# A change to a kernel

A Trainium2 kernel in raw Bass. Each change is traced through the code before it is run; then its result is given, and at the end why.

## The inputs

From the reference program:

~~~python
D_MODEL = 1024
BATCH = 1
SEQ = 512
DEPTH = 2
N_META = 16
BLOCK = 128
N_FRONT = BLOCK - N_META
ROPE_THETA = 500000.0
ROT_FRAC_DIV = 4
EPS = 1e-6
NEG_INF = -1e30
D_FF = 2816
DIFF_HEADS = 4
DIFF_HEAD_DIM = 64
DIFF_V_DIM = 2 * DIFF_HEAD_DIM
DIFF_EPS = 1e-5
MLA_HEADS = 4
MLA_NOPE = 128
MLA_ROPE = 64
MLA_V = 128
MLA_Q_RANK = 256
MLA_KV_RANK = 256
SWA_HEADS = 16
SWA_KV_HEADS = 2
SWA_GROUP = SWA_HEADS // SWA_KV_HEADS
SWA_HEAD_DIM = 64
WINDOW = 128
N_EVEN = (DEPTH + 1) // 2
N_ODD = DEPTH // 2
DIFF_QK_COLS = DIFF_HEADS * 2 * DIFF_HEAD_DIM
DIFF_V_COLS = DIFF_HEADS * DIFF_V_DIM
AB_SPLITS = (DIFF_QK_COLS,
             2 * DIFF_QK_COLS,
             2 * DIFF_QK_COLS + DIFF_V_COLS,
             2 * DIFF_QK_COLS + DIFF_V_COLS + MLA_Q_RANK,
             2 * DIFF_QK_COLS + DIFF_V_COLS + MLA_Q_RANK + MLA_KV_RANK)
AB_IN_COLS = AB_SPLITS[-1] + MLA_ROPE
AB_OUT_COLS = DIFF_V_COLS + MLA_HEADS * MLA_V
SWA_Q_COLS = SWA_HEADS * SWA_HEAD_DIM
~~~

The reference program's inputs, by name, type and shape:

~~~text
x: float32 [1, 512, 1024]
meta_tokens: float32 [16, 1024]
ffn1_norm: float32 [2, 1024]
ffn1_w_gate: float32 [2, 1024, 2816]
ffn1_w_up: float32 [2, 1024, 2816]
ffn1_w_down: float32 [2, 2816, 1024]
mix_norm: float32 [2, 1024]
ab_w_in: float32 [1, 1024, 2112]
diff_lambda_q1: float32 [1, 64]
diff_lambda_k1: float32 [1, 64]
diff_lambda_q2: float32 [1, 64]
diff_lambda_k2: float32 [1, 64]
diff_subln: float32 [1, 128]
mla_q_norm: float32 [1, 256]
mla_w_uq: float32 [1, 256, 768]
mla_kv_norm: float32 [1, 256]
mla_w_ukv: float32 [1, 256, 1024]
ab_w_out: float32 [1, 1024, 1024]
swa_w_qkv: float32 [1, 1024, 1280]
swa_b_qkv: float32 [1, 1280]
swa_sinks: float32 [1, 16]
swa_w_out: float32 [1, 1024, 1024]
swa_b_out: float32 [1, 1024]
ffn2_norm: float32 [2, 1024]
ffn2_w_gate: float32 [2, 1024, 2816]
ffn2_w_up: float32 [2, 1024, 2816]
ffn2_w_down: float32 [2, 2816, 1024]
final_norm: float32 [1024]
~~~

## The kernel

This version passes the check below. Parts that the changes do not touch are left out, as marked.

~~~python
from contextlib import ExitStack
import numpy as np
import concourse.bass as bass
from concourse import mybir
F32 = mybir.dt.float32
F32R = mybir.dt.float32r
BF16 = mybir.dt.bfloat16
ACT = mybir.ActivationFunctionType
ALU = mybir.AluOpType
AX = mybir.AxisListType
P = 128
D = 1024
KD = D // P
META = 16
SEQ = 512
T = META + SEQ
HALF_T = T // 2
F = 2816
FH = F // P // 2
# ... lines 20 to 25 left out
SH, SD = 16, 64
KT_MAX = FH
ZEROED = {"ab": 8, "late": 12, "swa": 16}
TILE_START = [0] + [META + P * i for i in range(4)]
# ... lines 30 to 35 left out
N_ROW = 4 * 64 + SH
# ... lines 37 to 45 left out
    def ps(self, pair):
        return pair[:, 0:len(self.chunks), 0:self.width]
    def sb(self, row):
        return row[:, self.first:T].rearrange("p (c n) -> p c n", c=len(self.chunks))
    def ps_at(self, pair, token, n):
        bank = (token - self.first) // self.width
        col = (token - self.first) % self.width
        return pair[:, bank, col:col + n]
ALL = Span(0)
OUT = Span(META)
class Tile:
    def __init__(self, kind, dst, index=0, k=KD, src="x", bias=None):
        self.kind, self.dst, self.index = kind, dst, index
        self.k, self.src, self.bias = k, src, bias
        self.jobs = []
        self.beats = None
class Item:
    def __init__(self, kind, i, hd, g, p):
        self.kind, self.i, self.hd, self.g, self.p = kind, i, hd, g, p
# ... lines 65 to 73 left out
        self.width = META + P * i if i else P
        self.chunks = ([(0, 0, self.width)] if self.width <= 512 else
                       [(c, c * HALF_T, HALF_T) for c in range(2)])
def ab_units():
    units = [[Tile("low_rank", "craw", i)] for i in range(4)]
    units += [[Tile("rope_m", "kr")]]
    uq = [Tile("plain", "mqn", i, 2, "cq") for i in range(4)]
    uq += [Tile("rope_m", "mqr", i, 2, "cq") for i in range(2)]
    ukv = [Tile("plain", "mkn", i, 2, "ckv") for i in range(4)]
    ukv += [Tile("value", "mv", i, 2, "ckv") for i in range(4)]
    units += [uq[0:3], uq[3:6], ukv[0:4], ukv[4:8]]
# ... lines 85 to 97 stand in the diff
    if which == "ab":
        for kind, g0 in (("mla", 0), ("diff", 5)):
            items += [Item(kind, i, hd, g0 + hd, i - 1) for hd in range(4) for i in range(1, 5)]
            items += [Item(kind, 0, hd, g0 + 4, hd) for hd in range(4)]
# ... lines 102 to 104 left out
def beats_of(items):
    beats = [{} for _ in range(len(items) + 6)]
    for it in items:
# ... lines 108 to 119 left out
        for step, beat in steps.items():
            assert step not in beats[beat]
            beats[beat][step] = it
    while not beats[-1]:
        beats.pop()
# ... lines 125 to 131 stand in the diff
        for k, n in zip(ks, tiles_each):
            at["o"] += n
            unit_k.append(k)
            unit_last.append(at["o"] - 1)
        stages.append(st)
# ... lines 137 to 144 left out
        st.update(last=True, norm=at["norm"], sq0=at["sq"])
        at["sq"] += KD
    def ffn(n, span):
        at["gated"] = 2 * FH * (n + 1)
        for half in range(2):
            first = half == 0
            units("gu", [KD] * 2 * FH, [1] * 2 * FH, w0=(2 * n + half) * 2 * FH, f0=(2 * n + half) * FH,
                  norm=at["norm"], span=span, stats=stats(span, at["sq"]) if first else None)
            st = units("dn", [FH] * KD, [1] * KD, k=FH, span=span, scale=0.5, weights="dn",
                       w0=(2 * n + half) * KD, act_lo=(2 * n + half + 1) * FH, last=False)
        splits_h(st)
    def projections(which, its_units):
        st = units("proj", [sum(t.k for t in ts) for ts in its_units], [len(ts) for ts in its_units],
                   which=which, units=its_units, norm=at["norm"], act_lo=at["gated"], stats=stats(ALL, at["sq"]))
        flat = [t for ts in its_units for t in ts]
# ... lines 160 to 164 left out
        for n, t in enumerate(flat):
# ... lines 166 to 170 left out
            if t.kind == "low_rank":
                at["sq"] += 1
                at["low"] += 1
                t.sq, t.low = at["sq"], at["low"]
                if t.index % 2:
                    t.jobs.append(("columns", at["a"], at["sq"]))
                    at["a"] += 1
# ... lines 178 to 185 stand in the diff
        tiles = {(t.dst, t.index): t for t in flat}
        items = attention_items(which)
        in_pair = [None, None]
        for m, it in enumerate(items):
# ... lines 190 to 208 left out
                it.after = None, tiles["dk", it.hd], tiles["dv", it.hd]
            elif it.kind == "swa" and it.i == 1:
                it.after = None, tiles["sq", it.hd], tiles["sv", 0]
            it.before = [items[m - k] if m >= k else None for k in range(5)]
        att["g"] = items[-1].g + 1
        st.update(flat=flat, items=items, beats=beats_of(items), groups=att["g"])
    def out_projection(weights, span, bias):
        st = units("dn", [KD] * KD, [1] * KD, k=KD, span=span, scale=1.0, bias=bias,
                   weights=weights, w0=0, act_lo=None, o_lo=att["g"])
        splits_h(st)
    def overlap(early, shared):
        proj, dn = stages[-2:]
# ... lines 221 to 237 left out
    stages.append(dict(kind="final", stats=stats(OUT, at["sq"])))
    return stages, unit_k, unit_last
def build(nc, x_t, w_gu, w_dn, w_ab, w_uq, w_ukv, w_abo, w_swa, w_swo, params, row, consts,
          tables, masks, out):
    stages, unit_k, unit_last = plan()
    ab, swa = (st for st in stages if st["kind"] == "proj")
    stats_of_ab = ab["stats"]["r"]
    ctx = ExitStack()
    with ctx:
        cursor = [(nc.sbuf_base + 31) // 32 * 32]
        def place(name, shape, dt, at=None):
            n = int(np.prod(shape[1:])) * (2 if dt == BF16 else 4)
            offset = cursor[0] if at is None else at
            if at is None:
                cursor[0] = (offset + n + 31) // 32 * 32
            return nc.alloc_sbuf_tensor_at(name, shape, dt, offset=offset)
        ROW = T * 4
# ... lines 255 to 260 left out
        act_lo = place("act_lo", [P, FH, T], F32R)
        raw = place("raw", [P, 2, KT_MAX * P], F32)
        w_hi = place("w_hi", [P, 2, KT_MAX * P], F32R)
        w_lo = place("w_lo", [P, 2, KT_MAX * P], F32R)
        at_square = cursor[0]
        square = place("square", [P, T], F32)
# ... lines 267 to 280 stand in the diff
        row_sum = place("row_sum", [P, 2, 8], F32)
        inv_sum = place("inv_sum", [P, 2, 8], F32)
        coef = place("coef", [P, 2], F32)
        sink_s = place("sink_s", [P, 8], F32)
        sink_e = place("sink_e", [P, 8], F32)
        neg_sink = place("neg_sink", [P, 16], F32)
# ... lines 287 to 294 stand in the diff
        pt_ab = place("pt_ab", [P, 2, 5 * P], F32, cursor[0] - 2 * ROW)
        cursor[0] += 2 * 5 * P * 4 - 2 * ROW
        cos_p, sin_p, cos_m, sin_m = (tab[:, i, :] for i in range(4))
        at_att = cursor[0]
# ... lines 299 to 305 left out
        kr = [(att[3], att[8])]
        first_squares = att[4:12]
        dq = att[0:3] + att[15:16]
        dk = [(att[i], att[i + 1]) for i in (4, 6, 9, 11)]
        dv = place("dv", [P, 5, 512], F32, at_att + 19 * ROW)
        mv = place("mv", [P, 5, 512], F32, at_att + 19 * ROW + 10240)
        sq = place("sq", [P, 8, T], F32, at_att)
        sq = [sq[:, i, :] for i in range(8)]
        sk = [place("sk", [P, T], F32, at_att + 8 * ROW)]
# ... lines 315 to 317 left out
        sk_win = place("sk_win", [P, 2, 4, 2 * P + META], F32, at_att + 9 * ROW + 29 * P * 4)
        dest = {"dq": dq, "dk": dk, "kr": kr, "mqn": mqn, "mqr": mqr, "mkn": mkn, "dv": dv,
                "mv": mv, "sq": sq, "sk": sk, "sv": sv}
        craw = place("craw", [P, 4, T], F32, at_act + 4 * ROW)
        pre = place("pre", [P, T], F32, at_act + 8 * ROW)
        turned = place("turned", [P, T], F32, at_act + 9 * ROW)
# ... lines 324 to 333 left out
        tiles_ps = [ctx.enter_context(nc.psum_tensor(f"tile{i}", [P, 2, 512], F32)) for i in range(2)]
        aux_ps = [ctx.enter_context(nc.psum_tensor(f"aux{i}", [P, 2, 512], F32)) for i in range(2)]
# ... lines 336 to 340 left out
        def sem(name):
            return ctx.enter_context(nc.semaphore(name))
        consts_in, tables_in, params_in = sem("consts_in"), sem("tables_in"), sem("params_in")
        h_in = [sem(f"h_in{i}") for i in range(4)]
        landed = [sem("landed0"), sem("landed1")]
        hi_ready = sem("hi_ready")
        lo_ready = sem("lo_ready")
        tile_full = sem("tile_full")
        tile_out = sem("tile_out")
        aux_full = sem("aux_full")
        aux_out = sem("aux_out")
# ... lines 352 to 360 left out
        act_lo_ready = sem("act_lo_ready")
        lam_ready = sem("lam_ready")
        lam_exp = sem("lam_exp")
# ... lines 364 to 369 stand in the diff
        exp_done = sem("exp_done")
        mix_ready = sem("mix_ready")
        pt_full = sem("pt_full")
# ... lines 373 to 384 left out
        zeroed = sem("zeroed")
# ... lines 386 to 391 left out
        def _(sp):
            sp.dma_start(raw[:, 0, 0:KD * P], w_gu[0, :, :]).then_inc(landed[0], 16)
            sp.dma_start(par[:, :], params).then_inc(params_in, 16)
            for part in range(4):
                ks = slice(part * KD // 4, (part + 1) * KD // 4)
                sp.dma_start(h[:, ks, :], x_t[:, ks, :]).then_inc(h_in[part], 16)
# ... lines 398 to 404 stand in the diff
                with sp.Fori(first, last) as i:
                    for c in range(2):
                        sp.wait_ge(lo_ready, i * 2 + (u0 + c - 1))
# ... lines 408 to 429 stand in the diff
            sp.wait_ge(stored, 16 * KD)
        @block.tensor
        def _(pe):
            def product(pair, span, blk, slot, x_hi, x_lo, start, stop):
                wh = w_hi[:, slot, blk * P:(blk + 1) * P]
                wl = w_lo[:, slot, blk * P:(blk + 1) * P]
                for n, (w, x) in enumerate(((wh, x_hi), (wh, x_lo), (wl, x_hi))):
                    for bank, t0 in span.chunks:
                        mm = pe.matmul(pair[:, bank, 0:span.width], w, x[:, t0:t0 + span.width],
                                       start=start and n == 0, stop=stop and n == 2)
                return mm
            def stats_columns(a, span, sq_done):
                pe.wait_ge(summed, sq_done)
                if a >= 2:
                    pe.wait_ge(aux_out, a - 1)
                for j, t0 in enumerate(span.stat_starts):
                    mm = pe.matmul(aux_ps[a % 2][:, 0, j:j + 1], square_sum[:, t0:t0 + P], one_col,
                                   start=True, stop=True)
                mm.then_inc(aux_full, 1)
            def stats_spread(a, span, r):
                pe.wait_ge(rstd_ready, r + 1)
                if a >= 2:
                    pe.wait_ge(aux_out, a - 1)
                for j, t0 in enumerate(span.stat_starts):
                    mm = pe.matmul(span.ps_at(aux_ps[a % 2], t0, P),
                                   rstd[:, j:j + 1].to_broadcast([P, P]), ident, start=True, stop=True)
                mm.then_inc(aux_full, 1)
            def gate_up(st):
                u0, o0, span, norm, s = st["u0"], st["o0"], st["span"], st["norm"], st["stats"]
                first = 0
                if s:
                    for c in range(2):
                        pe.wait_ge(lo_ready, u0 + c + 1)
                        if o0 + c >= 2:
                            pe.wait_ge(tile_out, o0 + c - 1)
                        for k in range(KD):
                            if c == 0:
                                pe.wait_ge(xg_lo_ready, KD * norm + k + 1)
                            mm = product(tiles_ps[(o0 + c) % 2], span, k, (u0 + c) % 2,
                                         xg_hi[:, k, :], xg_lo[:, k, :], k == 0, k == KD - 1)
                            if c == 1 and k == KD // 2:
                                stats_spread(s["a"] + 1, span, s["r"])
# ... lines 472 to 478 stand in the diff
                    for c in range(2):
                        pe.wait_ge(lo_ready, f * 2 + (u0 + c + 1))
                        pe.wait_ge(tile_out, f * 2 + (o0 + c - 1))
                        for k in range(KD):
                            mm = product(tiles_ps[(o0 + c) % 2], span, k, (u0 + c) % 2,
                                         xg_hi[:, k, :], xg_lo[:, k, :], k == 0, k == KD - 1)
                        mm.then_inc(tile_full, 1)
            def down(st):
                u0, o0, span, nk = st["u0"], st["o0"], st["span"], st["k"]
                if st["act_lo"]:
                    pe.wait_ge(act_lo_ready, st["act_lo"] - 1)
                else:
                    pe.wait_ge(o_lo, st["o_lo"])
                    rest = [k for k in range(nk) if k not in st["early"]]
                    for c in range(2):
                        for k in rest:
                            mm = product(tiles_ps[(o0 + c) % 2], span, k, (u0 + c) % 2,
                                         act_hi[:, k, :], act_lo[:, k, :], False, k == rest[-1])
                        mm.then_inc(tile_full, 1)
                with pe.Fori(0 if st["act_lo"] else 1, KD // 2) as i:
                    for c in range(2):
                        pe.wait_ge(lo_ready, i * 2 + (u0 + c + 1))
                        pe.wait_ge(tile_out, i * 2 + (o0 + c - 1))
                        for k in range(nk):
                            if k == nk - 1 and c == 0 and st["act_lo"]:
                                pe.wait_ge(act_lo_ready, st["act_lo"])
                            mm = product(tiles_ps[(o0 + c) % 2], span, k, (u0 + c) % 2,
                                         act_hi[:, k, :], act_lo[:, k, :], k == 0, k == nk - 1)
                        mm.then_inc(tile_full, 1)
            def early_blocks(proj, blocks):
                st = proj["out"]
                for c, k in blocks:
                    if k == st["early"][0]:
                        pe.wait_ge(lo_ready, st["u0"] + c + 1)
# ... lines 513 to 519 stand in the diff
                            act_hi[:, k, :], act_lo[:, k, :], k == st["early"][0], False)
            def auxiliary(jobs, pair=None):
                for what, a, of in jobs:
                    if what == "columns":
                        stats_columns(a, ALL, of)
                    elif what == "spread":
                        stats_spread(a, ALL, of)
                    else:
                        if of.bias is None:
                            pe.wait_ge(tile_out, of.o + 1)
                        else:
                            pe.wait_ge(biased, of.biased)
# ... lines 532 to 540 stand in the diff
                                pe.transpose(to[:, 0, (j - 1) * P:j * P],
                                             pre[:, TILE_START[j]:TILE_START[j] + P], ident)
                            mm = pe.transpose(to[:, 1, 0:P], pre[:, 0:P], ident)
                        mm.then_inc(aux_full, 1)
            def scores(it):
                q0 = TILE_START[it.i]
                if it.after:
                    plain, rope, value = it.after
                    if plain:
                        pe.wait_ge(tile_out, plain.o + 1)
                        pe.wait_ge(aux_out, plain.jobs[0][1] + 1)
                    pe.wait_ge(rope_done, rope.rope)
                    pe.wait_ge(aux_out, value.jobs[0][1] + 1)
                for c, (x, pair, before) in enumerate(it.sets):
# ... lines 555 to 557 left out
                    if it.kind == "swa":
                        lo = 0 if it.i > 1 else P
# ... lines 560 to 618 left out
            def turn_output(it):
# ... lines 620 to 626 left out
                mm.then_inc(o_turned, 1)
# ... lines 628 to 643 left out
            def projections(st):
                s, beats = st["stats"], iter(st["beats"])
                n = 0
                for at, its_tiles in enumerate(st["units"]):
                    u = st["u0"] + at
                    pe.wait_ge(lo_ready, u + 1)
                    blk = 0
                    for t in its_tiles:
                        if t.beats is None:
                            pe.wait_ge(tile_out, t.o - 1)
# ... lines 654 to 660 stand in the diff
                            src_hi, src_lo, k0 = xg_hi, xg_lo, 0
                        else:
                            src_hi, src_lo, k0 = act_hi, act_lo, 0 if t.src == "cq" else 2
                            pe.wait_ge(low_lo_ready, k0 + 2)
                        for k in range(t.k):
                            if n == 0:
                                pe.wait_ge(xg_lo_ready, KD * st["norm"] + k + 1)
                            mm = product(pair, ALL, blk, u % 2, src_hi[:, k0 + k, :],
# ... lines 669 to 677 left out
                        mm.then_inc(tile_full, 1)
# ... lines 679 to 818 left out
                for at, its_tiles in enumerate(st["units"]):
# ... lines 820 to 846 left out
        def _(dve):
            steps = [0]
            def step(ins):
                steps[0] += 1
                ins.then_inc(vec_step, 1)
                dve.wait_ge(vec_step, steps[0])
# ... lines 853 to 856 left out
            def residual_lo(norm, d, span):
                dve.wait_ge(xg_hi_ready, d + (norm * KD + 1))
                cols = slice(span.first, T)
                dve.scalar_tensor_tensor(
# ... lines 861 to 864 left out
                    op0=ALU.mult, op1=ALU.subtract).then_inc(xg_lo_ready, 1)
            def residual_square(sq0, d, span):
                row = h[:, bass.ds(d, 1), span.first:T].rearrange("p a n -> p (a n)")
                dve.wait_ge(summed, d + sq0)
                dve.tensor_tensor(square[:, span.first:T], row, row, ALU.mult).then_inc(squared, 1)
            def stats_mean(a, span, n_features):
                dve.wait_ge(aux_full, a + 1)
                n = len(span.stat_starts)
                dve.tensor_scalar(mean_sq[:, 0:n], aux_ps[a % 2][:, 0, 0:n], 1.0 / n_features, EPS,
                                  ALU.mult, ALU.add).then_inc(aux_out, 1)
            def stats_take(a, span, dst):
                dve.wait_ge(aux_full, a + 1)
                dve.tensor_copy(span.sb(dst[:, :]), span.ps(aux_ps[a % 2])).then_inc(aux_out, 1)
                dve.wait_ge(aux_out, a + 1)
            split_lo(0, KD)
            dve.wait_ge(params_in, 16)
            for d in range(KD):
                dve.wait_ge(h_in[d // 2], 16)
                residual_lo(0, d, ALL)
                if d:
                    dve.wait_ge(squared, d + 1)
                    so_far = first_squares[0] if d == 1 else square_sum
                    if d > 1:
                        dve.wait_ge(summed, d - 1)
# ... lines 889 to 898 stand in the diff
            ins.then_inc(lam_ready, 1)
            dve.wait_ge(lam_exp, 1)
            step(dve.tensor_tensor(lam[:, 4:5], lam[:, 3:4], lam[:, 2:3], ALU.subtract))
# ... lines 902 to 908 stand in the diff
                if s:
                    stats_mean(s["a"], span, D)
                    stats_take(s["a"] + 1, span, rbc)
                def feature(f, i, ks):
                    pair = [tiles_ps[(o0 + c) % 2] for c in range(2)]
                    dve.wait_ge(tile_full, i * 2 + (o0 + 1))
                    dve.tensor_tensor(span.sb(g_buf[:, :]), span.ps(pair[0]), span.sb(rbc[:, :]), ALU.mult
                                      ).then_inc(tile_out, 1)
                    split_lo(u0 + 2, ks[0], i)
                    dve.wait_ge(tile_full, i * 2 + (o0 + 2))
                    dve.tensor_tensor(span.sb(u_buf[:, :]), span.ps(pair[1]), span.sb(rbc[:, :]), ALU.mult
                                      ).then_inc(tile_out, 1)
                    dve.wait_ge(silu_ready, i + (f0 + 1))
                    dve.wait_ge(tile_out, i * 2 + (o0 + 2))
# ... lines 923 to 933 left out
            def down(st):
                u0, o0, span = st["u0"], st["o0"], st["span"]
                def pair(i, ks):
                    for c in range(2):
                        d = i * 2 + c
                        row = span.sb(h[:, bass.ds(d, 1), :].rearrange("p a n -> p (a n)"))
                        ps = span.ps(tiles_ps[(o0 + c) % 2])
                        dve.wait_ge(tile_full, i * 2 + (o0 + c + 1))
                        if st["weights"] == "dn":
                            ins = dve.scalar_tensor_tensor(out=row, in0=ps, scalar=0.5, in1=row,
                                                           op0=ALU.mult, op1=ALU.add)
                        elif st["bias"]:
                            ins = dve.scalar_tensor_tensor(out=row, in0=ps, scalar=par[:, bass.ds(d + C_BOUT, 1)],
                                                           in1=row, op0=ALU.add, op1=ALU.add)
                        else:
                            ins = dve.tensor_tensor(row, ps, row, ALU.add)
                        ins.then_inc(tile_out, 1)
                        if st["last"]:
                            dve.wait_ge(tile_out, i * 2 + (o0 + c + 1))
# ... lines 953 to 955 left out
                        if st["last"] and st["norm"] < NORMS - 1:
                            residual_lo(st["norm"], d, span)
                if st["act_lo"] is None:
                    dve.wait_ge(lo_ready, u0 + 2)
# ... lines 960 to 965 stand in the diff
                    if what == "columns":
                        stats_mean(a, ALL, 256)
# ... lines 968 to 1003 stand in the diff
                        cols = slice(of.index * P, (of.index + 1) * P)
                        dve.wait_ge(aux_full, a + 1)
                        dve.tensor_copy(dst[0:META, 0, cols], src[0:META, 1, 0:P])
                        dve.tensor_copy(dst[:, 1:5, cols],
                                        src[:, 0, :].rearrange("p (j n) -> p j n", j=4)
                                        ).then_inc(aux_out, 1)
            def maxima(it):
                for c, (x, pair, _) in enumerate(it.sets):
                    slot = scores_ps[pair]
                    dve.wait_ge(scores_full, x + 1)
                    if it.kind == "swa":
                        lo = 0 if it.i > 1 else P
# ... lines 1016 to 1018 left out
                        dve.scalar_tensor_tensor(out=neg_max[:, it.g % 2, k], in0=row_max[:, it.g % 2, k],
                                                 scalar=-it.scale,
                                                 in1=neg_sink[:, 2 * it.hd:2 * it.hd + 2],
                                                 op0=ALU.mult, op1=ALU.min).then_inc(max_ready, 1)
                    else:
                        k = 2 * it.p + c
                        src, axis = ((slot[:, 0, 0:it.width], AX.X) if len(it.chunks) == 1 else
                                     (slot[:, :, 0:HALF_T], AX.XY))
                        step(dve.tensor_reduce(row_max[:, it.g % 2, k:k + 1], src, axis, ALU.max))
                        dve.tensor_scalar(neg_max[:, it.g % 2, k:k + 1], row_max[:, it.g % 2, k:k + 1],
# ... lines 1029 to 1035 stand in the diff
            def combine(it):
                k = 2 * it.p
                dve.wait_ge(exp_done, it.sets[1][0] + 1)
                step(dve.reciprocal(coef[:, 0:1], row_sum[:, it.g % 2, k + 1:k + 2]))
                step(dve.scalar_tensor_tensor(out=coef[:, 1:2], in0=row_sum[:, it.g % 2, k:k + 1],
# ... lines 1041 to 1045 left out
                dve.scalar_tensor_tensor(out=mix[:, it.m % 2, 0:w], in0=e_diff[it.m % 2][1][:, 0:w],
                                         scalar=coef[:, 1:2], in1=e_diff[it.m % 2][0][:, 0:w],
                                         op0=ALU.mult, op1=ALU.add).then_inc(mix_ready, 1)
            def normalise(it):
                sums = row_sum[:, it.g % 2, :]
                if it.kind == "swa":
                    dve.wait_ge(sink_exp, it.hd + 1)
# ... lines 1053 to 1097 left out
            def projections(st):
# ... lines 1099 to 1102 left out
                for at, its_tiles in enumerate(st["units"]):
                    u = st["u0"] + at
                    for t in its_tiles:
# ... lines 1106 to 1109 left out
                        if t.kind in ("rope_p", "rope_m", "value"):
                            dst = pre
                        else:
                            dst = dest[t.dst][t.index]
                        r = rbcs[t.src]
                        if dst is pre and turned_last:
                            dve.wait_ge(rope_done, turned_last)
                        dve.tensor_tensor(ALL.sb(dst[:, :]), ALL.ps(pair), ALL.sb(r[:, :]), ALU.mult
                                          ).then_inc(tile_out, 1)
                        if t.bias is not None:
                            col = C_BQKV + t.bias
                            dve.wait_ge(tile_out, t.o + 1)
                            dve.tensor_scalar(pre[:, :], pre[:, :], par[:, col:col + 1], None, ALU.add
                                              ).then_inc(biased, 1)
                            dve.wait_ge(biased, t.biased)
                        if t.beats and t.beats[1][0]:
                            beat(next(beats))
                        if t is its_tiles[-1] and t.beats is None:
                            split_lo(u + 2, unit_k[u + 2])
                        if t.kind == "low_rank":
                            col = (C_QN, C_QN + 1, C_KVN, C_KVN + 1)[t.index]
                            dve.wait_ge(low_hi_ready, t.low)
                            dve.scalar_tensor_tensor(out=act_lo[:, t.index, :], in0=craw[:, t.index, :],
# ... lines 1133 to 1138 stand in the diff
                            beat(next(beats))
                for steps in beats:
                    beat(steps)
            dve.wait_ge(tables_in, 16)
            for st in stages:
# ... lines 1144 to 1149 left out
                else:
# ... lines 1151 to 1153 left out
                    for d in range(KD):
                        col = (NORMS - 1) * KD + d
                        dve.scalar_tensor_tensor(out=final[:, d, META:T], in0=h[:, d, META:T],
                                                 scalar=par[:, col:col + 1], in1=rbc[:, META:T],
                                                 op0=ALU.mult, op1=ALU.mult).then_inc(final_ready, 1)
        @block.gpsimd
        def _(pool):
# ... lines 1161 to 1177 left out
            def zeros(*rows):
                for row in rows:
                    zero_steps[0] += 1
                    pool.memset(row, 0.0).then_inc(zeroed, 1)
                    pool.wait_ge(zeroed, zero_steps[0])
# ... lines 1183 to 1200 left out
            def projections(st, taken):
                beats = iter(st["beats"])
                for at, its_tiles in enumerate(st["units"]):
                    u = st["u0"] + at
                    for t in its_tiles:
# ... lines 1206 to 1210 left out
                        if t.beats:
                            for _ in t.beats[0]:
                                beat(next(beats))
                            split_lo(u + 2, unit_k[u + 2])
                            for there in t.beats[1]:
                                if there:
                                    beat(next(beats))
# ... lines 1218 to 1224 stand in the diff
                if s:
                    rstd_of(s["a"], s["r"], len(s["span"].stat_starts))
                    taken = s["a"] + 1
                if st["kind"] == "proj":
                    pool.wait_ge(act_lo_ready, st["act_lo"])
# ... lines 1230 to 1234 left out
                if st["kind"] == "dn" and st["last"]:
                    if not st["act_lo"]:
                        pool.wait_ge(o_lo, st["o_lo"])
                    sum_squares(st["sq0"], KD, st["span"], taken)
                elif st["kind"] == "proj":
                    taken = projections(st, taken)
# ... lines 1241 to 1254 stand in the diff
        inv = np.power(f(500000.0), -np.arange(0, width, 2, dtype=f) / f(width)).astype(f)
        ang = pos[:, None] * inv[None, :]
        cos, sin = np.cos(ang).astype(f), np.sin(ang).astype(f)
        for p in range(P):
# ... lines 1259 to 1265 stand in the diff
    masks = np.concatenate([np.eye(P), np.where(k > q, 0.0, MASKED), np.where(k <= q, 0.0, MASKED)],
                           axis=1).astype(mybir.dt.np(BF16))
    return con, tab, masks
def kernel(**inputs):
# ... lines 1270 to 1272 left out
    def units(w):
# ... lines 1274 to 1287 left out
    w_ab = np.concatenate([cut[3], cut[4], cut[5], cut[5]] + by_head, axis=1)
# ... lines 1289 to 1307 left out
    row = np.concatenate([x["diff_lambda_q1"][0], x["diff_lambda_k1"][0], x["diff_lambda_q2"][0],
                          x["diff_lambda_k2"][0], x["swa_sinks"][0].reshape(2, 8).T.reshape(-1)])
    tokens = np.concatenate([x["meta_tokens"], x["x"][0]], axis=0)
    con, tab, masks = shape_constants()
# ... lines 1312 to 1327 left out
~~~

## The check

Each version is built for the chip and then run in the instruction-level simulator with its race detector on. The run must end, and the outputs must be finite and agree with the reference within bounds. A version can fail by a data race, a semaphore race, a deadlock, NaN or inf, wrong values, a read of memory that it has not written, or a refusal by the build. The simulator fills memory that was never written with NaN and refuses most reads of bytes that still belong to an earlier tile.

## Change 1, to the kernel above

~~~diff
--- before.py
+++ after.py
@@ -85,13 +85,16 @@
     for i in range(4):
         units += [[Tile("rope_p", "dq", i)], [Tile("rope_p", "dk", i)], [Tile("value", "dv", i)]]
     for n, unit in enumerate(units[9:]):
-        unit[0].beats = [(), (True, True)] if n == 0 else [(4,), (True, True)] if n < 9 else [(), (True, True)]
+        if unit[0].kind == "value":
+            unit[0].beats = [(4,) if n < 9 else (), (True, True)]
+        else:
+            unit[0].beats = [(3, 6) if 0 < n < 9 else (4,), (True, False)]
     return units
 def swa_units():
     units = [[Tile("rope_p", "sk", bias=0)], [Tile("value", "sv", bias=1)]]
     units += [[Tile("rope_p", "sq", i, bias=2 + i)] for i in range(8)]
     for n, unit in enumerate(units[2:]):
-        unit[0].beats = [(), (False, False)] if n == 0 else [(2, 5), (True, True)]
+        unit[0].beats = [(), (False, False)] if n == 0 else [(2, 4, 6), (True, False)]
     return units
 def attention_items(which):
     items = []
@@ -125,7 +128,7 @@
     return beats
 def plan():
     unit_k, unit_last, stages = [], [], []
-    at = dict(o=0, a=0, r=0, sq=KD, norm=0, rope=0, bias=0, low=0)
+    at = dict(o=0, a=0, r=0, sq=KD, norm=0, rope=0, bias=0, low=0, swap=0)
     att = dict(n=0, x=0, t=0, mix=0, g=0)
     def units(kind, ks, tiles_each, **more):
         st = dict(kind=kind, u0=len(unit_k), o0=at["o"], **more)
@@ -178,8 +181,12 @@
             elif t.kind in ("rope_p", "rope_m"):
                 at["rope"] += 1
                 t.rope = at["rope"]
-                t.jobs.append(("rotate", at["a"], t))
-                at["a"] += 1
+                if t.kind == "rope_m":
+                    t.jobs.append(("rotate", at["a"], t))
+                    at["a"] += 1
+                else:
+                    at["swap"] += 1
+                    t.swap = at["swap"]
             elif t.kind == "value":
                 t.jobs.append(("turn", at["a"], t))
                 at["a"] += 1
@@ -267,14 +274,17 @@
         at_square_sum = cursor[0]
         square_sum = place("square_sum", [P, T], F32)
         rbc = place("rbc", [P, T], F32)
-        con = place("con", [P, 3 * P + 2], F32)
+        con = place("con", [P, 2 * P + 2], F32)
         mask_bf = place("mask_bf", [P, 3 * P], BF16)
         par = place("par", [P, N_PARAMS], F32)
-        rows = place("rows", [P, N_ROW], F32)
+        sinks = place("sinks", [P, SH], F32)
+        at_swapped = cursor[0]
+        swapped = place("swapped", [P, T], F32)
+        lambdas = place("lambdas", [P, 256], F32, at_swapped)
+        lam_prod = place("lam_prod", [P, 64], F32, at_swapped + 1024)
         mean_sq = place("mean_sq", [P, 8], F32)
         rstd = place("rstd", [P, 8], F32)
         lam = place("lam", [P, 8], F32)
-        lam_prod = place("lam_prod", [P, 64], F32)
         gain_sub = place("gain_sub", [P, 1], F32)
         neg_max = place("neg_max", [P, 2, 8], F32)
         row_max = place("row_max", [P, 2, 8], F32)
@@ -287,8 +297,8 @@
         o_ms = place("o_ms", [P, 4], F32)
         o_mse = place("o_mse", [P, 4], F32)
         o_rstd = place("o_rstd", [P, 4], F32)
-        ident, rot_p, rot_m = con[:, 0:P], con[:, P:2 * P], con[:, 2 * P:3 * P]
-        one_col, minus_half = con[:, 3 * P:3 * P + 1], con[:, 3 * P + 1:3 * P + 2]
+        ident, rot_m = con[:, 0:P], con[:, P:2 * P]
+        one_col, minus_half = con[:, 2 * P:2 * P + 1], con[:, 2 * P + 1:2 * P + 2]
         ident_bf, window_bf = mask_bf[:, 0:P], mask_bf[:, P:3 * P]
         causal_bf = mask_bf[:, 2 * P:3 * P]
         tab = place("tab", [P, 4, T], F32)
@@ -364,6 +374,7 @@
         low_hi_ready = sem("low_hi_ready")
         low_lo_ready = sem("low_lo_ready")
         biased = sem("biased")
+        swap_in = sem("swap_in")
         rope_done = sem("rope_done")
         scores_full = sem("scores_full")
         max_ready = sem("max_ready")
@@ -398,7 +409,8 @@
             sp.dma_start(raw[:, 1, 0:KD * P], w_gu[1, :, :]).then_inc(landed[1], 16)
             sp.dma_start(con[:, :], consts).then_inc(consts_in, 16)
             sp.dma_start(mask_bf[:, :], masks).then_inc(consts_in, 16)
-            sp.dma_start(rows[:, :], row.partition_broadcast(P)).then_inc(consts_in, 16)
+            sp.dma_start(lambdas[:, :], row[0:256].partition_broadcast(P)).then_inc(consts_in, 16)
+            sp.dma_start(sinks[:, :], row[256:N_ROW].partition_broadcast(P)).then_inc(consts_in, 16)
             sp.dma_start(tab[:, :, :], tables).then_inc(tables_in, 16)
             sources = {"dn": w_dn, "abo": w_abo, "swo": w_swo}
             def load_pairs(src, w0, u0, k, first, last):
@@ -408,22 +420,41 @@
                         sp.dma_start(raw[:, (u0 + c) % 2, 0:k * P],
                                      src[bass.ds(i * 2 + (w0 + c), 1), :, :].rearrange("a p n -> (a p) n")
                                      ).then_inc(landed[(u0 + c) % 2], 16)
+            def swap(t):
+                if t.bias is None:
+                    sp.wait_ge(tile_out, t.o + 1)
+                else:
+                    sp.wait_ge(biased, t.biased)
+                if t.rope > 1:
+                    sp.wait_ge(rope_done, t.rope - 1)
+                for start in (0, 64):
+                    for to, frm in ((0, 8), (8, 0)):
+                        sp.dma_start(swapped[start + to:start + to + 8, :], pre[start + frm:start + frm + 8, :]
+                                     ).then_inc(swap_in, 16)
             for st in stages:
                 if st["kind"] == "gu":
                     load_pairs(w_gu, st["w0"], st["u0"], KD, 0 if st["u0"] else 1, FH)
                 elif st["kind"] == "dn":
-                    load_pairs(sources[st["weights"]], st["w0"], st["u0"], st["k"], 0, KD // 2)
-                elif st["kind"] == "proj" and st["which"] == "swa":
-                    load_pairs(w_swa, 0, st["u0"], KD, 0, 5)
+                    load_pairs(sources[st["weights"]], st["w0"], st["u0"], st["k"],
+                               0 if st["act_lo"] else 2, KD // 2)
                 elif st["kind"] == "proj":
                     u0 = st["u0"]
-                    load_pairs(w_ab, 0, u0, KD, 0, 2)
-                    for n, src in ((4, w_ab[4, :, :]), (5, w_uq[0, :, :]), (6, w_uq[1, :, :]),
-                                   (7, w_ukv[0, :, :]), (8, w_ukv[1, :, :])):
-                        sp.wait_ge(lo_ready, u0 + n - 1)
-                        sp.dma_start(raw[:, (u0 + n) % 2, 0:unit_k[u0 + n] * P], src
-                                     ).then_inc(landed[(u0 + n) % 2], 16)
-                    load_pairs(w_ab, 5, u0 + 9, KD, 0, 6)
+                    if st["which"] == "ab":
+                        loads = ([w_ab[n, :, :] for n in range(5)] + [w_uq[n, :, :] for n in range(2)] +
+                                 [w_ukv[n, :, :] for n in range(2)] + [w_ab[n, :, :] for n in range(5, 17)])
+                    else:
+                        loads = [w_swa[n, :, :] for n in range(10)]
+                    loads += [sources[st["out"]["weights"]][n, :, :] for n in range(4)]
+                    loaded = 0
+                    for n, its_tiles in enumerate(st["units"] + [None]):
+                        while loaded < min(n + 4, len(loads)):
+                            u = u0 + loaded
+                            sp.wait_ge(lo_ready, u - 1)
+                            sp.dma_start(raw[:, u % 2, 0:unit_k[u] * P], loads[loaded]).then_inc(landed[u % 2], 16)
+                            loaded += 1
+                        for t in its_tiles or []:
+                            if t.kind == "rope_p":
+                                swap(t)
             for d in range(KD):
                 sp.wait_ge(final_ready, d + 1)
                 sp.dma_start(out[:, d, :], final[:, d, META:T]).then_inc(stored, 16)
@@ -472,7 +503,7 @@
                         mm.then_inc(tile_full, 1)
                         if c == 0:
                             if norm == 0:
-                                pe.wait_ge(consts_in, 48)
+                                pe.wait_ge(consts_in, 64)
                             stats_columns(s["a"], span, s["sq"])
                     first = 1
                 with pe.Fori(first, FH) as f:
@@ -513,7 +544,8 @@
                         pe.wait_ge(o_lo, st["early_o_lo"])
                         if (st["o0"] + c) % 2 == 0:
                             pe.wait_ge(tile_out, st["o0"])
-                            pe.wait_ge(aux_out, proj["flat"][-1].jobs[-1][1] + 1)
+                            if proj["flat"][-1].jobs:
+                                pe.wait_ge(aux_out, proj["flat"][-1].jobs[-1][1] + 1)
                         else:
                             pe.wait_ge(exp_done, proj["last_set"] + 1)
                     product(tiles_ps[(st["o0"] + c) % 2], st["span"], k, (st["u0"] + c) % 2,
@@ -532,9 +564,8 @@
                         pe.wait_ge(aux_out, a - 1)
                         to = pair or aux_ps[a % 2]
                         if what == "rotate":
-                            rot = rot_p if of.kind == "rope_p" else rot_m
                             for bank, t0 in ALL.chunks:
-                                mm = pe.matmul(to[:, bank, 0:HALF_T], rot, pre[:, t0:t0 + HALF_T],
+                                mm = pe.matmul(to[:, bank, 0:HALF_T], rot_m, pre[:, t0:t0 + HALF_T],
                                                start=True, stop=True)
                         else:
                             for j in range(1, 5):
@@ -654,7 +685,7 @@
                             pair = tiles_ps[t.o % 2]
                         else:
                             pe.wait_ge(tile_out, t.o)
-                            if n and st["flat"][n - 1].beats is not None:
+                            if n and st["flat"][n - 1].beats is not None and st["flat"][n - 1].jobs:
                                 pe.wait_ge(aux_out, st["flat"][n - 1].jobs[-1][1] + 1)
                             pair = tiles_ps[0]
                         if t.src == "x":
@@ -889,10 +920,10 @@
                     dve.tensor_tensor(square_sum[:, :], so_far[:, :], first_squares[d][:, :], ALU.add
                                       ).then_inc(summed, 2 if d == KD - 1 else 1)
             split_lo(1, KD)
-            dve.wait_ge(consts_in, 48)
+            dve.wait_ge(consts_in, 64)
             for n in range(2):
-                step(dve.tensor_tensor(lam_prod[:, :], rows[:, 128 * n:128 * n + 64],
-                                       rows[:, 128 * n + 64:128 * n + 128], ALU.mult))
+                step(dve.tensor_tensor(lam_prod[:, :], lambdas[:, 128 * n:128 * n + 64],
+                                       lambdas[:, 128 * n + 64:128 * n + 128], ALU.mult))
                 ins = dve.tensor_reduce(lam[:, n:n + 1], lam_prod[:, :], AX.X, ALU.add)
                 if n == 0:
                     step(ins)
@@ -902,7 +933,7 @@
             step(dve.tensor_scalar(lam[:, 5:6], lam[:, 4:5], LAMBDA_INIT, None, ALU.subtract))
             step(dve.tensor_scalar(gain_sub[:, :], par[:, C_SUBLN:C_SUBLN + 1], 1.0 - LAMBDA_INIT, None,
                                    ALU.mult))
-            step(dve.tensor_scalar(neg_sink[:, :], rows[:, 256:256 + SH], -1.0, None, ALU.mult))
+            step(dve.tensor_scalar(neg_sink[:, :], sinks[:, :], -1.0, None, ALU.mult))
             def gate_up(st):
                 u0, o0, f0, span, s = st["u0"], st["o0"], st["f0"], st["span"], st["stats"]
                 cols = slice(span.first, T)
@@ -960,6 +991,37 @@
                 with dve.Fori(0, KD // 2 - 1) as i:
                     pair(i, (st["k"], st["k"]))
                 pair(KD // 2 - 1, unit_k[u0 + KD:u0 + KD + 2])
+            def place_turned(t, part):
+                dst = dest[t.dst][t.index]
+                if t.dst in ("dk", "kr", "sk"):
+                    dve.wait_ge(zeroed, ZEROED["swa" if t.dst == "sk" else "late"
+                                               if t.dst == "dk" and t.index > 1 else "ab"])
+                if t.dst in ("dk", "kr"):
+                    dve.tensor_tensor(dst[0][0:64, :], part[0:64, :], turned[0:64, :], ALU.add)
+                    dve.tensor_tensor(dst[1][64:P, :], part[64:P, :], turned[64:P, :], ALU.add
+                                      ).then_inc(rope_done, 1)
+                elif t.dst == "sk":
+                    step(dve.tensor_tensor(dst[:, :], part[:, :], turned[:, :], ALU.add))
+                    for kv in range(2):
+                        half = slice(64 * kv, 64 * (kv + 1))
+                        dve.tensor_copy(sk_win[half, kv, :, 2 * P:2 * P + META],
+                                        dst[half, 0:META].unsqueeze(1).to_broadcast([64, 4, META]))
+                        for i in range(1, 5):
+                            lo = 0 if i > 1 else P
+                            k0 = TILE_START[i] - P + lo
+                            cp = dve.tensor_copy(sk_win[half, kv, i - 1, lo:2 * P],
+                                                 dst[half, k0:k0 + 2 * P - lo])
+                    cp.then_inc(rope_done, 1)
+                else:
+                    dve.tensor_tensor(dst[:, :], part[:, :], turned[:, :], ALU.add
+                                      ).then_inc(rope_done, 1)
+            def rotate_partial(t):
+                if t.bias is None:
+                    dve.wait_ge(tile_out, t.o + 1)
+                dve.tensor_tensor(turned[:, :], pre[:, :], cos_p, ALU.mult)
+                dve.wait_ge(swap_in, 64 * t.swap)
+                step(dve.tensor_tensor(swapped[:, :], swapped[:, :], sin_p, ALU.mult))
+                place_turned(t, swapped)
             def auxiliary(jobs, pair=None):
                 for what, a, of in jobs:
                     src = pair or aux_ps[a % 2]
@@ -968,36 +1030,13 @@
                     elif what == "spread":
                         stats_take(a, ALL, rbc_q if of == stats_of_ab + 1 else rbc_kv)
                     elif what == "rotate":
-                        cos, sin = (cos_p, sin_p) if of.kind == "rope_p" else (cos_m, sin_m)
-                        dst = dest[of.dst][of.index]
-                        if of.dst in ("dk", "kr", "sk"):
-                            dve.wait_ge(zeroed, ZEROED["swa" if of.dst == "sk" else "late"
-                                                       if of.dst == "dk" and of.index > 1 else "ab"])
                         dve.wait_ge(tile_out, of.o + 1)
-                        step(dve.tensor_tensor(turned[:, :], pre[:, :], cos, ALU.mult))
+                        step(dve.tensor_tensor(turned[:, :], pre[:, :], cos_m, ALU.mult))
                         dve.wait_ge(aux_full, a + 1)
-                        dve.tensor_tensor(ALL.sb(pre[:, :]), ALL.ps(src), ALL.sb(sin), ALU.mult
+                        dve.tensor_tensor(ALL.sb(pre[:, :]), ALL.ps(src), ALL.sb(sin_m), ALU.mult
                                           ).then_inc(aux_out, 1)
                         dve.wait_ge(aux_out, a + 1)
-                        if of.dst in ("dk", "kr"):
-                            dve.tensor_tensor(dst[0][0:64, :], pre[0:64, :], turned[0:64, :], ALU.add)
-                            dve.tensor_tensor(dst[1][64:P, :], pre[64:P, :], turned[64:P, :], ALU.add
-                                              ).then_inc(rope_done, 1)
-                        elif of.dst == "sk":
-                            step(dve.tensor_tensor(dst[:, :], pre[:, :], turned[:, :], ALU.add))
-                            for kv in range(2):
-                                half = slice(64 * kv, 64 * (kv + 1))
-                                dve.tensor_copy(sk_win[half, kv, :, 2 * P:2 * P + META],
-                                                dst[half, 0:META].unsqueeze(1).to_broadcast([64, 4, META]))
-                                for i in range(1, 5):
-                                    lo = 0 if i > 1 else P
-                                    k0 = TILE_START[i] - P + lo
-                                    cp = dve.tensor_copy(sk_win[half, kv, i - 1, lo:2 * P],
-                                                         dst[half, k0:k0 + 2 * P - lo])
-                            cp.then_inc(rope_done, 1)
-                        else:
-                            dve.tensor_tensor(dst[:, :], pre[:, :], turned[:, :], ALU.add
-                                              ).then_inc(rope_done, 1)
+                        place_turned(of, pre)
                     else:
                         dst = dest[of.dst]
                         dve.wait_ge(zeroed, ZEROED["swa" if of.dst == "sv" else "ab"])
@@ -1029,7 +1068,7 @@
                                           -it.scale, None, ALU.mult).then_inc(max_ready, 1)
                 if it.kind == "swa" and it.last:
                     dve.wait_ge(max_ready, it.sets[0][0] + 1)
-                    two = rows[:, 256 + 2 * it.hd:258 + 2 * it.hd].unsqueeze(1).to_broadcast([P, 4, 2])
+                    two = sinks[:, 2 * it.hd:2 * it.hd + 2].unsqueeze(1).to_broadcast([P, 4, 2])
                     dve.tensor_tensor(sink_s[:, :].rearrange("p (i v) -> p i v", v=2),
                                       neg_max[:, it.g % 2, :].rearrange("p (i v) -> p i v", v=2),
                                       two, ALU.add).then_inc(sink_sum, 1)
@@ -1133,6 +1172,8 @@
                                                      scalar=par[:, col:col + 1], in1=act_hi[:, t.index, :],
                                                      op0=ALU.mult, op1=ALU.subtract).then_inc(low_lo_ready, 1)
                         auxiliary(t.jobs, None if t.beats is None else tiles_ps[0])
+                        if t.kind == "rope_p":
+                            rotate_partial(t)
                         if t.kind in ("rope_p", "rope_m"):
                             turned_last = t.rope
                         if t.beats and t.beats[1][1]:
@@ -1218,7 +1259,8 @@
                 for steps in beats:
                     beat(steps)
                 return taken
-            pool.wait_ge(consts_in, 48)
+            pool.memset(swapped[:, META * 24:T], 0.0) if False else None
+            pool.wait_ge(consts_in, 64)
             taken = 0
             for st in stages:
                 s = st.get("stats")
@@ -1241,14 +1283,12 @@
     return nc
 def shape_constants():
     f = np.float32
-    rot = np.zeros((2, P, P), f)
-    for n, half, width in ((0, 8, 16), (1, 32, 64)):
-        for start in (0, 64):
-            for j in range(half):
-                rot[n, start + half + j, start + j] = -1.0
-                rot[n, start + j, start + half + j] = 1.0
-    con = np.concatenate([np.eye(P, dtype=f), rot[0], rot[1], np.ones((P, 1), f),
-                          np.full((P, 1), -0.5, f)], axis=1)
+    rot = np.zeros((P, P), f)
+    for start in (0, 64):
+        for j in range(32):
+            rot[start + 32 + j, start + j] = -1.0
+            rot[start + j, start + 32 + j] = 1.0
+    con = np.concatenate([np.eye(P, dtype=f), rot, np.ones((P, 1), f), np.full((P, 1), -0.5, f)], axis=1)
     tab = np.zeros((P, 4, T), f)
     pos = np.arange(T, dtype=f)
     for n, width in ((0, 16), (1, 64)):
@@ -1259,7 +1299,8 @@
             d = p % 64
             if d < width:
                 tab[p, 2 * n] = cos[:, d % (width // 2)]
-                tab[p, 2 * n + 1] = sin[:, d % (width // 2)]
+                sign = -1 if n == 0 and d < width // 2 else 1
+                tab[p, 2 * n + 1] = sign * sin[:, d % (width // 2)]
             else:
                 tab[p, 2 * n] = 1.0
     q, k = np.arange(P)[:, None], np.arange(P)[None, :]
~~~

### Trace

1. The hunks, in order.
- `ab_units`/`swa_units`: beat positions only.
- `plan`: counter `swap`; a `rope_p` tile gets `t.swap` and no job, while `rope_m` keeps its `rotate` job and aux index.
- Placement: `con` loses 128 columns, `rows` becomes `sinks` plus `lambdas`, `swapped` is `[P, T]`, and `lambdas` and `lam_prod` lie over its start.
- Constant slices follow the smaller `con`; new semaphore `swap_in`.
- Sync queue: two row loads, the projection loader, `swap(t)`, and `dn` loads from pair 2 after a projection.
- `pe`: waits of 64, guards on `jobs`, rotation only with `rot_m`.
- `dve`: `lambdas`/`sinks`, `place_turned`, `rotate_partial`, and its call after `auxiliary`.
- `pool`: a conditional memset expression and a wait of 64.
- Host: one rotation matrix and a signed sine table.

2. Do the beat counts still match? For ab the twelve units formerly consumed 2 + 8·3 + 3·2 = 32. Now n=0 takes (4,) plus one True = 2; each n=1..8 takes 3; n=9 and n=10 take 2 each; n=11 takes () plus two = 2. The total is 32 again, and after each unit the cumulative count is unchanged. For swa, two plus two became three plus one, so 4 per unit. Diff head 2 begins at item 28, while dv2 sits at n=8, where 26 beats have been taken. Head 3 begins at item 32, after all twelve units. The visible order supports these positions; the offsets inside `beats_of` are left out.

3. Constant loads: `con`, `mask_bf`, `lambdas`, `sinks` give 4·16 = 64, matching the changed waits. The slices are 256 columns and 272−256 = 16 = SH. `lambdas` covers bytes 0..1023 of `swapped` and `lam_prod` bytes 1024..1279. `swapped` is 528·4 = 2112 bytes. The net growth is 2112 + 64 − 1088 − 256 − 512 = 320 bytes; the full space total cannot be formed from what is printed.

4. Is overwriting `lambdas` by a swap ordered? Its readers on `dve` precede all tiles. The first `rope_p` tile follows kr, mqr0 and mqr1, so its `t.rope` is 4. `sp.wait_ge(tile_out, t.o + 1)` follows a `dve` evacuation issued after the lambda steps, whose reads were waited on through `step` and `lam_exp`. The overlay has no visible race.

5. Can the loader lock up? At unit n it has loaded through n+3, whose load waits `lo_ready >= u0+n+2`, so unit n+1 must be split. Unit n−1 performs `split_lo(u + 2...)`, on `dve` or `pool`, before unit n's rotation is needed. At n=0 this concerns unit 1, split by the preceding stage. A middle ab trip, n=12, loads relative unit 15 after unit 13 was split by unit 11. Last ab trip: 21 units plus 4 output loads make 25; unit 20 allows 24, and the `None` trip loads the 25th after `lo_ready >= u0+23`. The output stage then starts at pair 2, which is its unit 4. Swa has 10+4 = 14 by the same count. No cycle appears.

6. Are `pre` and `swapped` protected across tiles? The transfers wait for `tile_out` (or `biased`) and, past the first rotation, `rope_done >= t.rope - 1`. `dve` waits `swap_in >= 64*t.swap`: four transfers of 16. For tile swap=1 that is 64, for swap=2 it is 128. The next four cannot start before the prior `rope_done`, so later increments cannot fill an earlier wait. The Trainium skill's page "DMA: Bandwidth & Descriptors" says only the full completion count means all data landed; here all four full counts are required. The next `pre` write waits `rope_done` for `turned_last`, which comes after the transfers have finished reading. This access closes.

7. Does the `turned` write reach its reader? `turned = pre * cos_p` is followed by `step(...)` on the same `dve` queue, and the wait on that later instruction precedes `place_turned`. The skill's VectorE page warns of stale same-engine reads but reports that an intervening DVE op or the semaphore removes them. Both are present here.

8. Dropped `aux_out` waits: a `rope_p` tile no longer uses `tiles_ps[0]` for a rotation result. `pe.wait_ge(tile_out, t.o)` covers its only evacuation, and value tiles still have jobs and keep the second wait. In `early_blocks` the last swa tile is a `sq` tile with no job, covered by `tile_out >= st["o0"]`. Closed.

9. Table arithmetic: destination d=0 takes `pre[8]` times −sin; d=8 takes `pre[0]` times +sin. The removed matrix had −1 at `[start+8+j, start+j]` and +1 at the mirror. The signs agree for the 16 rotated rows. For d≥16, `tab[p, 2*n] = 1.0` while the sine row stays zero.

10. Who writes the other rows of `swapped`? The transfers with start 0 and 64 write partitions 0–7, 8–15, 64–71 and 72–79. Partitions 16–63 and 80–127 get none. Yet `dve.tensor_tensor(swapped[:, :], swapped[:, :], sin_p, ALU.mult)` reads all 128 partitions and 528 columns. On partition 16, columns 0..255 hold `lambdas` and 256..319 hold `lam_prod`. Columns 320..527 have no writer.

11. Could `pool.memset(swapped[:, META * 24:T], 0.0) if False else None` supply them? Python evaluates only `None`, so no instruction is issued. The name is new, so an unchanged left-out line cannot write it by name. By address, the cursor gives it fresh bytes between `sinks` and `mean_sq`. The printed aliases there are `lambdas` and `lam_prod`, reaching column 319; `pt_ab` reaches back only over the last half of `tab`. An unseen alias from `at_square` or `at_square_sum` would have to cross `con`, `par` and `sinks`, which are still in use.

12. Does the zero sine hide this? Columns 320..527 hold the simulator's NaN fill, and NaN · 0 is NaN. On partition 16 of the first `dq` tile, `swapped` becomes NaN there. `place_turned` then computes `dst = part + turned`, so `dq[0]` is NaN in those columns, and the diff scores contract over these features. Columns 0..319 are finite and vanish under zero. Later tiles reread the stored NaN, which never clears. This occurs on every schedule.

13. Weighing: beats, loader, semaphores, signs and overlay order close on the visible lines. The certain fault is the full-height multiply over unwritten rows. Never-written bytes are filled with NaN, so the failure should surface as NaN at the first partial rotation and then in the diff attention. The root is an unwritten read, leaving G as the nearby label; the forecast is NaN appearing on the way.

Verdict before the run: it produces NaN or inf (chance of passing: 4 in 100).

### Result

The version read memory that it had not written, or went out of bounds.

~~~text
RuntimeError: Attempt to read data for sbuf tensor swapped_64 (id: 21) accessed memory that's potentially conflicting with
  - lambdas_65 (line 260, 
~~~

## Trying a fix

Step 10 found this read. The `swapped_64` access is `rotate_partial`'s full-height multiply; `lambdas_65` is the overlay whose bytes remain on partitions 16–63 and 80–127, so refusal precedes step 12's NaN. The message is cut after line 260. `dve` must clear `swapped` after the lambda reads.

~~~diff
--- before.py
+++ after.py
@@ -935,4 +935,5 @@
                                    ALU.mult))
             step(dve.tensor_scalar(neg_sink[:, :], sinks[:, :], -1.0, None, ALU.mult))
+            step(dve.memset(swapped[:, :], 0.0))
             def gate_up(st):
                 u0, o0, f0, span, s = st["u0"], st["o0"], st["f0"], st["span"], st["stats"]
@@ -1260,5 +1261,4 @@
                     beat(steps)
                 return taken
-            pool.memset(swapped[:, META * 24:T], 0.0) if False else None
             pool.wait_ge(consts_in, 64)
             taken = 0
~~~

The memset follows every printed read of `lambdas` and `lam_prod`, and `step` waits for it before any later `tile_out` that releases a swap. All 128 partitions and 528 columns then belong to `swapped`; unrotated rows stay zero under the zero sine. It adds one `vec_step` count, after the earlier ones, and no space. The refusal came before the new loader and beats were fully exercised, so a hidden ordering fault remains the main risk. Chance of passing: 77 in 100.

The patched version passed the check.

The run confirms that one `dve.memset` behind the `step` of `neg_sink` ends the refusal, and that the loader, beats and swaps pass with it; the patched version was not run on a chip. The patch cures the fault. It clears the 32 swapped rows too, which the transfers overwrite anyway, and gives up no part of the change. Deleting the inert `pool` line changes nothing, since it issued no instruction. No other printed place needed mending for the check to pass.

## Why change 1 failed

The check's rule decides the case: most reads of bytes that still belong to an earlier tile are refused, and so is this one, whatever factor it is multiplied by. Before the change the partial rotation was a matmul with `rot_p` into PSUM, which wrote every row that the `sin` product then read, and `rows` and `lam_prod` had bytes of their own.

On a chip the leftover lambda values are finite and `sin_p` is zero there, so the named bytes vanish. Columns 320..527 would hold whatever SBUF held; a NaN or inf there would survive the zero. Harm is therefore unclear, and not run.

The trace in hindsight. The forecast reached the faulty instruction but not the first sign: the read was refused, and no NaN was reported. Step 10 decided it. Step 12 is right about the product alone, but false in "This occurs on every schedule": columns 0..255 still belong to `lambdas`, so in the check the read is refused and no NaN is stored. Step 13 is false in "the failure should surface as NaN at the first partial rotation": the multiply's read takes in 256 columns written as `lambdas`, and the check refuses it before any NaN is reported. Step 2 says "so 4 per unit"; the first `sq` unit takes 0, the other seven take 4. Steps 2 and 11 leaned partly on left-out lines. The pass of the patched version settles the other doubts for the simulator only; its memset also removes the NaN columns, and the in-place multiply by a zero sine keeps those rows at zero for later tiles.

To carry over. When a full write is replaced by partial writes into a buffer, compare the bytes written with the bytes read. If the read is wider, ask which earlier name owns the rest: in this check most reads of bytes that still belong to an earlier tile are refused and bytes never written hold NaN, and a zero factor in a `dve` multiply like this one helps against neither.
